# A change to a kernel

A Trainium2 kernel in raw Bass. Each change is traced through the code before it is run; then its result is given, and at the end why.

## The inputs

From the reference program:

~~~python
D_MODEL = 1024
BATCH = 1
SEQ = 512
DEPTH = 1
CHUNK = 64
Q_BLOCK = 128
MEM_TOKENS = 256
D_MIX = D_MODEL
RWKV_HEAD = 64
RWKV_WIDTH = D_MIX // 2
RWKV_HEADS = RWKV_WIDTH // RWKV_HEAD
DECAY_LORA = 64
AAA_LORA = 64
GATE_LORA = 128
RWKV_COLS = 3 * RWKV_WIDTH + DECAY_LORA + AAA_LORA + GATE_LORA
GN_EPS = 64e-5
DIFF_WIDTH = D_MIX - RWKV_WIDTH
DIFF_HEADS = 4
DIFF_VDIM = DIFF_WIDTH // DIFF_HEADS
DIFF_QKDIM = DIFF_VDIM // 2
DIFF_COLS = 3 * DIFF_WIDTH
D_IN_TOTAL = RWKV_COLS + DIFF_COLS
MEM_HEADS = 4
MEM_HEAD_DIM = D_MODEL // MEM_HEADS
D_FF = 4 * D_MODEL
RMS_EPS = 1e-5
NEG_INF = -1e30
DEPTH_2 = 2
HEAD_DIM = 128
EPS = 1e-6
N_HEADS_A = 4
A_WIDTH = N_HEADS_A * HEAD_DIM
IDX_HEADS = 8
IDX_DIM = 64
IDX_TOPK_MAX = 256
N_HEADS_B = 4
GLA_DK = 64
GLA_DV = 128
GLA_GATE_RANK = 16
GLA_TAU = 16.0
B_WIDTH = N_HEADS_B * GLA_DV
N_HEADS_C = 8
C_WIDTH = N_HEADS_C * HEAD_DIM
SB_QBLOCK = 128
ROPE_THETA = 500000.0
ROPE_FRACTION = 4
D_FF_2 = 4 * D_MODEL
def setup_inputs(seed=0):
    out = dict(first_inputs(seed))
    for name, value in second_inputs(seed + 1).items():
        if name != "x":
            out[name + "_2"] = value
    return out
def setup_inputs(seed=0):
    import zlib
    import numpy as np
    out = dict(_drawn_inputs(seed))
    spreads = {}
    factors = {'a0': 2.705,
     'k_k': 2.719,
     'lnx_b': 4.222,
     'norm_mem_w': 6.081,
     'norm_src_w': 4.614,
     'gq_a_2': 8.0,
     'gk_a_2': 8.0,
     'g_gla_2': 6.909,
     'gq_c_2': 8.0,
     'gk_c_2': 8.0}
    for name, (base, spread) in spreads.items():
        noise = np.random.default_rng([zlib.crc32(name.encode()), seed]).standard_normal(out[name].shape)
        drawn = base * np.exp(spread * noise) if base else spread * noise
        out[name] = __import__('jax').numpy.asarray(drawn.astype(out[name].dtype))
    for name, factor in factors.items():
        out[name] = (out[name] * factor).astype(out[name].dtype)
    return out
~~~

## The kernel

This version passes the check below. Parts that the changes do not touch are left out, as marked.

~~~python
from contextlib import ExitStack
import math
import numpy as np
import concourse.bass as bass
from concourse import mybir
F32 = mybir.dt.float32
F32R = mybir.dt.float32r
ACT = mybir.ActivationFunctionType
ALU = mybir.AluOpType
AX = mybir.AxisListType
LN_EXP = "natural_log_exp_and_others"
P = 128
S = 512
KT = 8
TT = S // P
# ... lines 16 to 51 left out
VECS = [("norm_mix", 8), ("norm_mem", 8), ("norm_src", 8), ("norm_mlp", 8), ("norm_final", 8),
        ("g_mix0", 8), ("g_ffn0", 8), ("g_mix1", 8), ("g_ffn1", 8),
        ("mu", 14), ("w0", 4), ("a0", 4), ("k_k", 4), ("k_a", 4), ("r_k", 4), ("lnx_w", 4), ("lnx_b", 4),
        ("lam", 4), ("subln", 1), ("gq_a", 1), ("gk_a", 1), ("gq_c", 1), ("gk_c", 1), ("g_gla", 1),
# ... lines 56 to 121 left out
        self.sems, self.own, self.n, self.latest = sems, own, {}, None
    def inc(self, name=None):
        name = name or self.own
        self.n[name] = self.n.get(name, 0) + 1
        self.latest = (self.sems[name], self.n[name])
        return self.sems[name], 1
def build(nc, x_d, mem_d, w_d, c_d, v_d, out_d):
    ctx = ExitStack()
    with ctx:
# ... lines 131 to 139 left out
        HN, (HNR,) = sb_both("HN", [P, KT, S])
# ... lines 141 to 144 left out
        AR, AR_PARTS = sb_both("AR", [P, NA, S])
# ... lines 146 to 148 left out
        PB = [ctx.enter_context(nc.psum_tensor(f"PB{i}", [P, S], F32)) for i in range(8)]
        names = ["w_used", "w_round", "w_split", "x_hi", "x_lo", "vt_ev", "vt_tr", "hid_sq", "hid_hi", "half_h", "act_step",
                 "dve_step", "stage", "mem_in", "c_in", "c_rest", "v_in", "stored", "norm_h", "norm_sq", "norm_acc", "norm_ms",
                 "norm_rs", "norm_out", "sq_used", "fin_sq", "fin_used", "fin_rs1", "fin_ms2", "fin_rs2", "rs_ab", "rs_tok", "rs_tok_ev",
                 "ev_act", "ev_dve", "c_ev", "lora_in", "kk_sq", "bonus_in", "prep_mm", "prep_act", "prep_dve", "sig_ready",
                 "kkln_in", "kk_rs", "cs_ready", "exp_ready", "exp_used", "lam_in", "lam_mm", "lam_exp", "sc_mm", "sc_max",
                 "sc_exp", "prob", "tr_mm", "tr_ev", "pv_mm", "o_ev", "on_sq", "on_mm", "on_rs", "on_out", "ch_in", "ch_tr",
                 "ch_trev", "tu_mm", "tu_in", "aq_mm", "aq_ev", "bq_mm", "bq_ev", "l_in", "lv_x", "lv_xev", "lv_tu", "lv_tev",
                 "lv_uev", "p1_mm", "p1_ev", "ta_mm", "ta_ev", "w1_mm", "w1_ev", "g_ev", "sa_mm", "ys_mm",
# ... lines 158 to 164 stand in the diff
        slot_loaded = [ctx.enter_context(nc.semaphore(f"slot_loaded{i}")) for i in range(RING)]
        def cst(name, a=0, b=None):
            o, n = CO[name]
            return C[:, o + a:o + (n if b is None else b)]
        def vec(name, a=0, b=None):
            o, n = VO[name]
            return V[:, o + a:o + (n if b is None else b)]
# ... lines 172 to 185 left out
        STEPS = {"diff": [(h, t) for h in range(4) for t in range(TT)],
                 "mem": [(h, t) for h in range(4) for t in range(TT)],
                 "A": [(h, t) for h in range(4) for t in range(TT)],
                 "C": [(h, t) for h in range(8) for t in range(TT)]}
# ... lines 190 to 213 left out
        AQ_, BQ_, TU_, X_, L_ = ((41, 43), (45, 47), (49, 21), 51, (52, 53))
        TOKA, TOKB, TOKK, TOKV = ([pk(a, 1, 128) for a in ab] for ab in ((54, 63), (55, 56), (57, 58), (59, 60)))
# ... lines 216 to 229 left out
        SPLITS = {"mix": [53, 54, 55, 56, 57, 59, 60, 58], "src": None, "out": range(24, 32), "mem": range(24, 32),
                  "mo": range(0, 8), "mlp0": range(48, 56), "ab": [34, 56, 57, 58, 59, 60, 61, 62],
                  "oab": range(18, 26), "mlp1": range(40, 48), "c": range(48, 56), "oc": range(8, 16),
                  "mlp2": range(40, 48)}
        ORDER = {"oab": (4, 5, 6, 7, 0, 1, 2, 3)}
# ... lines 235 to 237 left out
        def x_full(x, k):
            return MN[:, k, :] if x == "src" else MO[:, k, :] if x == "mo" else CQ[:, k, :] if x == "oc" else HN[:, k, :]
# ... lines 240 to 244 left out
        IQ, IK, MISC = AR[:, 0:4, :], AR[:, 4, :], AR[:, 47, :]
        QA, KA, VA = AR[:, 6:10, :], AR[:, 10:14, :], AR[:, 14:18, :]
        GQ, GK, GV, OG = AR[:, 18:20, :], AR[:, 20:22, :], AR[:, 22:26, :], AR[:, 26:30, :]
# ... lines 248 to 250 left out
        FLN, RS1, FMS, RSAB = AR[:, 41, :], AR[:, 42, :], AR[:, 43, :], AR[:, 63, :]
# ... lines 252 to 254 left out
        GQE, GKE, ATT = AR[:, 48:50, :], AR[:, 50:52, :], AR[:, 52:56, :]
# ... lines 256 to 258 left out
        GSQ = AR[:, 44:48, :]
# ... lines 260 to 265 left out
        VT = {"diff": 0, "mem": 4, "ab": 12, "c": 20}
        EV2 = 50
        EV3 = EV2 + 13
        QK_AT, V_AT = range(10, 26, 2), range(11, 26, 2)
        EVD = {i: n + 1 for n, i in enumerate([*range(5, 10), *QK_AT, *range(26, 30)])}
# ... lines 271 to 273 left out
        INDEX_STEPS = [(t, h) for t in range(1, TT) for h in range(8)]
# ... lines 275 to 307 left out
                    pool.wait_ge(sems["w_used"], u - 1)
# ... lines 309 to 314 left out
        def _(act):
# ... lines 316 to 321 left out
            def f(out, in_, func, **k):
                return act.activation(out, in_, func, **k)
# ... lines 324 to 335 left out
            def round_plane(x, k):
                f(x_hi(x, k), x_full(x, k), ACT.Copy).then_inc(*A.inc("x_hi"))
# ... lines 338 to 343 left out
                act.wait_ge(sems["w_used"], UNIT[name] + i + 1)
# ... lines 345 to 363 left out
            for p in range(4):
                act.wait_ge(sems["prep_mm"], p + 1)
                f(SIG[:, p, :], PB[4 + p][:, :], ACT.Sigmoid, bias=vec("w0", p, p + 1)).then_inc(*A.inc("prep_act"))
            for p in range(4):
                act.wait_ge(sems["prep_mm"], 4 + p + 1)
                f(AG[:, p, :], PB[4 + p][:, :], ACT.Sigmoid, bias=vec("a0", p, p + 1)).then_inc(*A.inc("prep_act"))
# ... lines 370 to 405 left out
            for i in range(len(steps) + PIPE + 2):
# ... lines 407 to 418 left out
                if 0 <= j < len(steps) and steps[j][1] == TT - 1:
# ... lines 420 to 425 left out
                if 0 <= j < len(steps) and steps[j][1] == TT - 1:
# ... lines 427 to 443 left out
            def y_evict(t):
                act.wait_ge(sems["y_mm"], t + 1)
                for c in range(2):
                    o = t * P + 64 * c
                    f(HN[:, 0:4, o:o + 64], PB[5 + c][:, 0:256].rearrange("p (a n) -> p a n", n=64), ACT.Copy).then_inc(*A.inc("y_ev"))
            for n in range(4):
                tokens_ev(0, n, (7, 3, 7, 5)[n])
            for t in range(TT):
# ... lines 452 to 471 left out
            y_evict(TT - 1)
            act.dma_start(MT, mem_d).then_inc(sems["mem_in"], 16)
            act.preload_act_table_set("natural_log")
            for p in range(4):
                act.wait_ge(sems["gn_c"], p + 1)
                f(SIG[:, p, :], HN[:, p, :], ACT.Square).then_inc(*A.inc("gn_sq"))
# ... lines 478 to 515 left out
            for i in range(len(steps) + PIPE):
# ... lines 517 to 524 left out
                if i >= PIPE:
# ... lines 526 to 529 left out
                    if t == TT - 1:
                        act.wait_ge(sems["o_ev"], i - PIPE + 1)
                        round_plane("mo", 2 * h)
                        round_plane("mo", 2 * h + 1)
                if i % 2 and i < 12:
                    mem_query(2 + i // 2)
            split_residual(N_MLP, "mlp0", lambda k: vec("norm_mlp", k, k + 1), RL, ACC)
# ... lines 537 to 546 left out
            for k in range(KT):
                act.wait_ge(sems["norm_h"], RES[N_FINAL] + k + 1)
                f(x_hi("ab", k), H[:, k, :], ACT.Copy, scale=GFM[:, k:k + 1]).then_inc(*A.inc("x_hi"))
# ... lines 550 to 552 left out
                f(FSQ2[:, k % 2, :] if k else ACC2, H[:, k, :], ACT.Square, scale=vec("norm_final", k, k + 1))\
# ... lines 554 to 563 left out
            def token_rs(n):
                act.wait_ge(sems["rs_tok"], n + 1)
                f(RSTOK, PB[4][:, 0:TT], ACT.Copy).then_inc(*A.inc("rs_tok_ev"))
                act.wait_ge(*A.latest)
            def scaled_tokens(dst, bank):
                for t in range(TT):
                    ins = f(dst[:, tile(t)], PB[bank][:, tile(t)], ACT.Copy, scale=RSTOK[:, t:t + 1])
                ins.then_inc(*A.inc("ev_act"))
            def head_rstd(j, bank, out, done, nm, nr):
                act.wait_ge(sems[nm], j + 1)
                if j >= 2:
                    act.wait_ge(sems[done], j - 1)
# ... lines 576 to 582 stand in the diff
                    n = V_AT.index(i - 1)
                    act.wait_ge(sems["vt_tr"], VT["ab"] + n + 1)
                    scaled_tokens(v_plane(n), 2)
                if i < 5 or i in V_AT:
                    dst = IQ[:, i, :] if i < 4 else IK if i == 4 else v_plane(V_AT.index(i))
                    act.wait_ge(sems["w_used"], UNIT["i_q"] + i + 1)
                    f(dst, PB[i % 2][:, :], ACT.Copy).then_inc(*A.inc("ev_act" if i < 5 else "vt_ev"))
                if i == 26:
                    for n in range(2):
                        act.wait_ge(sems["ke_tr"], n + 1)
# ... lines 593 to 600 stand in the diff
                        f(GE[1][:, p, :], GE[0][:, p, :], ACT.Abs).then_inc(*A.inc())
                    act.wait_ge(*A.latest)
                    f(GE[1], GE[1], ACT.Exp, scale=-1.0).then_inc(*A.inc())
                    act.wait_ge(*A.latest)
# ... lines 605 to 612 left out
                if i in QK_AT:
# ... lines 614 to 616 left out
                    act.wait_ge(sems["ev_dve"], EVD[i])
# ... lines 618 to 627 left out
                if i == 12:
                    act.wait_ge(sems["g_ed"], 1)
                    f(GEB, GB, ACT.Exp, scale=1.0 / 16).then_inc(*A.inc("g_eb"))
                    f(GED, GED, ACT.Exp, scale=1.0 / 16).then_inc(*A.inc("g_ede"))
                if i == 28:
                    for h in range(4):
                        act.wait_ge(sems["go_mm"], h + 1)
                        f(GSQ[:, h, :], PB[4 + h][:, :], ACT.Square).then_inc(*A.inc("go_sq"))
            act.preload_act_table_set(LN_EXP)
            for h in range(4):
                act.wait_ge(sems["go_nm"], h + 1)
                f(GSQ[:, h, :], PB[2 + h % 2][:, :], ACT.Ln, scale=1.0 / P, bias=sc("eps2")).then_inc(*A.inc("go_ln"))
# ... lines 640 to 648 stand in the diff
                if i < len(steps):
                    w = (steps[i][1] + 1) * P
                    act.wait_ge(sems["sc_max"], b + i + 1)
                    if i >= 2:
                        act.wait_ge(sems["tr_mm"], b + i - 1)
                    f(APR[:, i % 2, 0:w], PB[i % 2][:, 0:w], ACT.Exp, bias=nmax(i), accum_out=psum_of(i))\
# ... lines 655 to 660 stand in the diff
                    f(HN[:, h, tile(t)], PB[3 + (i - PIPE) % 2][:, 0:P], ACT.Copy).then_inc(*A.inc("o_ev"))
                    if t == TT - 1:
                        act.wait_ge(sems["o_ev"], 16 + i - PIPE + 1)
                        round_plane("oab", h)
            split_residual(N_FFN0, "mlp1", lambda k: vec("g_ffn0", k, k + 1), RL, ACC)
            rstd(N_FFN0, "eps2")
            mlp(1)
            split_residual(N_MIX1, "c", lambda k: vec("g_mix1", k, k + 1), RL, ACC)
# ... lines 669 to 683 left out
            for r in C_ROUNDS:
# ... lines 685 to 689 left out
                    act.wait_ge(sems["sc_mm"], b + i + 1)
# ... lines 691 to 724 left out
                    act.wait_ge(sems["w_used"], UNIT["c_in"] + c_unit(r // 2, 2) + 1)
# ... lines 726 to 730 left out
                if r >= 3:
# ... lines 732 to 734 left out
                    if t == 2:
                        act.wait_ge(sems["o_ev"], 32 + r - 2)
                        round_plane("oc", h)
            split_residual(N_FFN1, "mlp2", lambda k: vec("g_ffn1", k, k + 1), RL, ACC)
# ... lines 739 to 741 left out
        def _(dve):
# ... lines 743 to 748 left out
            def tt(out, a, b, op):
                return dve.tensor_tensor(out, a, b, op)
            def stt(out, a, scalar, b, op0, op1):
                return dve.scalar_tensor_tensor(out, a, scalar, b, op0, op1)
# ... lines 753 to 762 left out
            def rest(x, k, n=None):
                dve.wait_ge(sems["x_hi"], SPLIT_NO[x] * KT + (k if n is None else n) + 1)
                tt(x_lo(x, k), x_full(x, k), x_hi(x, k).bitcast(F32), ALU.subtract).then_inc(*D.inc("x_lo"))
            def scale_out(n, src, w, width=S, x=None):
                dve.wait_ge(sems["norm_rs"], RS_DONE[n])
                for k in range(KT):
                    stt(x_full(x, k) if x else src(k), src(k), vec(w, k, k + 1), RS[:, 0:width], ALU.mult, ALU.mult)\
                        .then_inc(*D.inc("norm_out"))
                if x:
                    for k in range(KT):
                        rest(x, k)
            def residual(n, unit, bank, per=1):
                for k in range(KT):
                    dve.wait_ge(sems["w_used"], UNIT[unit] + per * (k + 1))
# ... lines 777 to 782 left out
            def split_residual(n, unit, bank, x, w, sq, acc, per=1):
                base = SPLIT_NO[x] * KT
                for k in range(KT + 1):
                    if k < KT:
                        dve.wait_ge(sems["w_used"], UNIT[unit] + per * (k + 1))
                        tt(H[:, k, :], H[:, k, :], PB[bank(k)][:, :], ALU.add).then_inc(*D.inc("norm_h"))
                    if k:
                        dve.wait_ge(sems["x_hi"], base + k)
                        stt(x_lo(x, k - 1), H[:, k - 1, :], w(k - 1), x_hi(x, k - 1).bitcast(F32), ALU.mult, ALU.subtract)\
# ... lines 792 to 797 left out
            def hidden(n, half):
                done = 32 * n + 16 * half
                up = UNIT[f"up{n}{'ab'[half]}"]
                if half == 0:
                    dve.wait_ge(sems["norm_rs"], RS_DONE[RSN[n]])
                for j in range(17):
                    if j < 16:
                        dve.wait_ge(sems["w_used"], up + j + 1)
                        if done + j >= 2:
                            dve.wait_ge(sems["mlp_a"], done + j - 1)
                        stt(RL[:, j % 2, :], PB[j % 4][:, :], 0.0, RS, ALU.max, ALU.mult).then_inc(*D.inc("relu"))
# ... lines 809 to 815 left out
                    dve.wait_ge(sems["w_used"], UNIT[f"down{n}a"] + 2 * (k + 1))
# ... lines 817 to 822 left out
            tt(LAMP, vec("lam", 0, 2), vec("lam", 2, 4), ALU.mult).then_inc(*D.inc("lam_in"))
            ts(SUBW, vec("subln"), 0.8, None, ALU.mult).then_inc(*D.inc())
            ts(KA1, vec("k_a"), -1.0, 1.0, ALU.mult, ALU.add).then_inc(*D.inc())
            tt(GFM, vec("norm_final"), vec("g_mix0"), ALU.mult).then_inc(*D.inc())
# ... lines 827 to 835 left out
            def shift(m, name=None):
# ... lines 837 to 840 left out
                stt(cur, TMP[:, m % 2, :], vec("mu", m, m + 1), cur, ALU.mult, ALU.add).then_inc(*D.inc(name))
# ... lines 842 to 846 left out
            for p in range(4):
                ts(KK[:, p, :], PX[:, K0 + p, 1:PW], vec("k_k", p, p + 1), None, ALU.mult).then_inc(*D.inc())
# ... lines 849 to 853 left out
            for p in range(4):
                dve.wait_ge(sems["prep_act"], 4 + p + 1)
                ts(TMP[:, p % 2, :], AG[:, p, :], vec("k_a", p, p + 1), KA1[:, p:p + 1], ALU.mult, ALU.add).then_inc(*D.inc())
# ... lines 857 to 859 left out
                stt(BON[:, p, :], PX[:, R0 + p, 1:PW], vec("r_k", p, p + 1), PX[:, K0 + p, 1:PW], ALU.mult, ALU.mult)\
# ... lines 861 to 886 left out
            for i in range(len(steps) + PIPE + 2):
                if i < len(steps):
                    w = (steps[i][1] + 1) * P
                    dve.wait_ge(sems["sc_mm"], i + 1)
                    banks = [PB[4 + 2 * (i % 2)], PB[5 + 2 * (i % 2)]]
                    for pb in banks:
                        tt(pb[:, w - 64:w], pb[:, w - 64:w], cst("chunk_bias"), ALU.add).then_inc(*D.inc())
                    dve.wait_ge(*D.latest)
                    for m, pb in enumerate(banks):
                        rd(nmax(i, m), pb[:, 0:w], ALU.max, negate=True).then_inc(*D.inc("sc_max" if m else None))
                j = i - 1
                if 0 <= j < len(steps):
                    w = (steps[j][1] + 1) * P
                    dve.wait_ge(sems["sc_exp"], 2 * (j + 1))
# ... lines 901 to 906 left out
                    stt(PR1[:, j % 2, 0:w], PR1[:, j % 2, 0:w], recip(j, 0), PR2[:, j % 2, 0:w], ALU.mult, ALU.add)\
                        .then_inc(*D.inc("prob"))
                j = i - PIPE - 1
                if 0 <= j < len(steps) and steps[j][1] == TT - 1:
                    h = steps[j][0]
                    dve.wait_ge(sems["on_rs"], h + 1)
                    stt(HN[:, 4 + h, :], PB[2 + h % 2][:, :], SUBW, OLN, ALU.mult, ALU.mult).then_inc(*D.inc("on_out"))
# ... lines 914 to 924 left out
            def decays(t):
                ech = ECH[:, :, 2 * t:2 * t + 2].unsqueeze(3).to_broadcast([P, 4, 2, 64])
                for src, dst in ((AG[:, :, tile(t)], BP), (PX[:, K0:K0 + 4, 1 + t * P:1 + (t + 1) * P], KP)):
                    tt(dst.rearrange("p a (c n) -> p a c n", n=64), src.rearrange("p a (c n) -> p a c n", n=64), ech, ALU.mult)\
                        .then_inc(*D.inc("ch_in"))
            def masked(t, name, plane, banks, mask):
                dve.wait_ge(sems[name + "_mm"], t + 1)
                for q in range(2):
                    tt(quads(AR[:, plane + q, :], 2), quads(PB[banks[q]][:, :], 2), pair_mask(mask), ALU.mult)\
                        .then_inc(*D.inc(name + "_ev"))
            def first_inverse(t):
                dve.wait_ge(sems["tu_mm"], t + 1)
                dst = [AR[:, TU_[t % 2]:TU_[t % 2] + 2, 256 * q:256 * q + 256].rearrange("p k (e n) -> p k e n", n=64) for q in range(2)]
                for q in range(2):
                    tt(dst[q], quads(PB[5 + q][:, :], 2), pair_mask("m_low0"), ALU.mult).then_inc(*D.inc())
                dve.wait_ge(*D.latest)
                for q in range(2):
                    tt(dst[q], eye24, dst[q], ALU.subtract).then_inc(*D.inc("tu_in"))
# ... lines 943 to 972 left out
            for t in range(TT):
# ... lines 974 to 1001 left out
            for p in range(4):
                dve.wait_ge(sems["gn_mm"], p + 1)
                stt(HN[:, p, :], PB[p][:, :], -1.0 / 64, HN[:, p, :], ALU.mult, ALU.add).then_inc(*D.inc("gn_c"))
# ... lines 1005 to 1008 left out
            for p in range(4):
                dve.wait_ge(sems["gn_rs"], p + 1)
                stt(HN[:, p, :], HN[:, p, :], vec("lnx_w", p, p + 1), SIG[:, p, :], ALU.mult, ALU.mult).then_inc(*D.inc())
            dve.wait_ge(*D.latest)
            for p in range(4):
                stt(HN[:, p, :], HN[:, p, :], vec("lnx_b", p, p + 1), BON[:, p, :], ALU.add, ALU.add).then_inc(*D.inc())
            dve.wait_ge(*D.latest)
            for p in range(4):
                tt(HN[:, p, :], HN[:, p, :], GT[:, p, :], ALU.mult).then_inc(*D.inc("mix_out"))
            for k in range(KT):
                rest("out", k)
# ... lines 1020 to 1022 left out
            for i in range(len(steps) + 1):
                if i < len(steps):
                    dve.wait_ge(sems["sc_mm"], BASE["mem"] + i + 1)
# ... lines 1026 to 1028 left out
                    dve.wait_ge(sems["sc_exp"], EXPB["mem"] + j + 1)
# ... lines 1030 to 1033 left out
                if j >= 0 and steps[j][1] == TT - 1:
                    rest("mo", 2 * steps[j][0])
                    rest("mo", 2 * steps[j][0] + 1)
            rest("mo", 6)
            rest("mo", 7)
            split_residual(N_MLP, "mem_o", lambda k: k % 4, "mlp0", lambda k: vec("norm_mlp", k, k + 1), RL, ACC)
            mlp(0)
            base = SPLIT_NO["ab"] * KT
            for k in range(KT + 1):
                if k < KT:
                    dve.wait_ge(sems["w_used"], UNIT["down0b"] + 2 * (k + 1))
                    tt(H[:, k, :], H[:, k, :], PB[6 + k % 2][:, :], ALU.add).then_inc(*D.inc("norm_h"))
                if k:
                    dve.wait_ge(sems["x_hi"], base + k)
                    stt(x_lo("ab", k - 1), H[:, k - 1, :], GFM[:, k - 1:k], x_hi("ab", k - 1).bitcast(F32), ALU.mult, ALU.subtract)\
# ... lines 1049 to 1060 left out
            tt(RSAB, RS1, FLN, ALU.mult).then_inc(*D.inc("rs_ab"))
            dve.wait_ge(*D.latest)
            tt(COSI, cst("cos_i"), RSAB, ALU.mult).then_inc(*D.inc())
            tt(SINI, cst("sin_i"), RSAB, ALU.mult).then_inc(*D.inc())
            dve.wait_ge(*D.latest)
            ts(GQS, vec("gq_a"), P ** -0.5, None, ALU.mult).then_inc(*D.inc())
            ts(GCS, vec("gq_c"), P ** -0.5, None, ALU.mult).then_inc(*D.inc())
            def rope(j):
                cos, sin = (COSI, SINI) if j < 5 else (cst("cos_a"), cst("sin_a"))
                x = rope_plane(j)
                dve.wait_ge(sems["rope_mm"], j + 1)
                tt(T1, PB[3][:, :], sin, ALU.mult).then_inc(*D.inc())
                tt(x, x, cos, ALU.mult).then_inc(*D.inc())
                dve.wait_ge(*D.latest)
                tt(x, x, T1, ALU.add).then_inc(*D.inc("rope_ev"))
            def evict(i):
                dst, s_ = ((MISC, 1.0) if i == 5 else (GQ[:, i - 6, :], 0.125) if i < 8 else (GK[:, i - 8, :], 1.0) if i < 10 else
                           (rope_plane(5 + QK_AT.index(i)), 1.0) if i in QK_AT else (OG[:, i - 26, :], 1.0))
                dve.wait_ge(sems["w_used"], UNIT["i_q"] + i + 1)
                stt(dst, PB[i % 2][:, :], s_, RSAB, ALU.mult, ALU.mult).then_inc(*D.inc("ev_dve"))
            def final_scale(k):
                stt(H[:, k, :], H[:, k, :], vec("norm_final", k, k + 1), RS1, ALU.mult, ALU.mult).then_inc(*D.inc())
            for j in range(5):
                if j >= 3:
                    evict(2 + j)
                rope(j)
                if j < 4:
# ... lines 1088 to 1093 left out
            evict(7)
            for p in range(2):
                dve.wait_ge(sems["gate_mm"], p + 1)
                ts(GE[0][:, p, :], PB[4 + p][:, :], vec("b_gate", p, p + 1), None, ALU.add).then_inc(*D.inc("gate_in"))
            dve.wait_ge(sems["gate_ln"], 1)
            stt(GB, GE[0], 0.0, GE[1], ALU.min, ALU.subtract).then_inc(*D.inc())
# ... lines 1100 to 1104 left out
            def rel(l, dst):
                s = LEVELS[l]
                g = GB.rearrange("p a (g n) -> p (a g) n", n=2 * s)
                tt(dst.rearrange("p a (g n) -> p (a g) n", n=2 * s), g, g[:, :, s - 1:s].to_broadcast([P, 1024 // (2 * s), 2 * s]),
# ... lines 1109 to 1112 left out
            for n, (t, h) in enumerate(INDEX_STEPS):
                w = (t + 1) * P
                if n % 6 == 0 and n < 18:
                    evict(8 + n // 6)
# ... lines 1117 to 1119 left out
                else:
                    dve.wait_ge(*D.latest)
                    stt(SCORE[:, t, 0:w], RLU[:, n % 2, 0:w], IW[:, t, h:h + 1], SCORE[:, t, 0:w], ALU.mult, ALU.add)\
                        .then_inc(*D.inc("idx_acc"))
            dve.wait_ge(*D.latest)
            for t in range(1, TT):
# ... lines 1126 to 1131 left out
            def a_scale(j):
                x = rope_plane(5 + j)
                dve.wait_ge(sems["a_rs"], j + 1)
                stt(x, x, GQS if j < 4 else vec("gk_a"), RA[:, j % 2, :], ALU.mult, ALU.mult).then_inc(*D.inc("a_sc"))
# ... lines 1136 to 1145 left out
            def topk_end(t):
# ... lines 1147 to 1158 left out
                stt(EQ[:, 0:w], WORK[:, 0:w], NGT, EQ[:, 0:w], ALU.is_le, ALU.mult).then_inc(*D.inc())
# ... lines 1160 to 1163 left out
            rounds = [(t, n) for t in range(1, TT) for n in range(16)]
            for i in range(11, 27):
                if i in QK_AT or i == 26:
                    evict(i)
                if i in LEVEL_AT:
                    l = LEVEL_AT[i]
                    mask = cst("gla_mask", 7 * P, 8 * P) if l == 0 else cst("gla_mask", (l - 1) * P, l * P)
                    for x, n in enumerate(LEVEL_ORDER):
                        dve.wait_ge(sems["lvl_mm"], 4 * l + x + 1)
                        if l == 0:
                            dst, src = (v.rearrange("p (a n) -> p a n", n=P) for v in (ATT[:, n, :], PB[4 + n][:, :]))
                            tt(dst, src, mask.unsqueeze(1).to_broadcast([P, 4, P]), ALU.mult).then_inc(*D.inc("lvl_ev"))
                        else:
                            size = LEVELS[l]
                            dst, src = (v.rearrange("p (a g h n) -> p a g h n", a=4, h=2, n=size)[:, :, :, 1, :]
                                        for v in (ATT[:, n, :], PB[4 + n][:, :]))
                            some = mask.bitcast(mybir.dt.uint32).rearrange("p (g h n) -> p g h n", h=2, n=size)[:, :, 1, :]
                            dve.copy_predicated(dst, some.unsqueeze(1).to_broadcast([P, 4, 64 // size, size]), src)\
                                .then_inc(*D.inc("lvl_ev"))
                    if l < 7:
                        dve.wait_ge(sems["lv_e"], l + 1)
                        for dst, src, half in ((GQE, GQ, 1), (GKE, GK, 0)):
                            size = LEVELS[l + 1]
                            d_, s_, e_ = (v if l == 0 else v.rearrange("p a (g h n) -> p (a g) h n", h=2, n=size)[:, :, half, :]
                                          for v in (dst, src, GE[(l + 1) % 2]))
                            tt(d_, s_, e_, ALU.mult).then_inc(*D.inc("lv_in"))
                    else:
                        dve.wait_ge(sems["g_ede"], 1)
                        tt(GKE, GK, GED, ALU.mult).then_inc(*D.inc("ke_in"))
                        tt(GQE, GQ, GEB, ALU.mult).then_inc(*D.inc("ke_in"))
# ... lines 1194 to 1203 left out
            evict(27)
            for t in range(3):
                dve.wait_ge(sems["kv2_mm"], max(t + 1, 2))
                bank, o = (6, 256 * t) if t < 2 else (7, 0)
                dve.wait_ge(sems["g_eb"], 1)
                if t == 0:
                    dve.tensor_copy(GSH[:, 1, :], PB[bank][:, o:o + 256]).then_inc(*D.inc("sh_ev"))
                else:
                    dve.wait_ge(*D.latest)
                    for p in range(2):
                        e = t * P + P - 1
                        stt(GSH[:, t + 1, p * P:(p + 1) * P], GSH[:, t, p * P:(p + 1) * P], GEB[:, p, e:e + 1],
# ... lines 1216 to 1228 stand in the diff
                    h, t = steps[i]
                    w = (t + 1) * P
                    dve.wait_ge(sems["sc_mm"], BASE["A"] + i + 1)
                    pb = PB[i % 2]
# ... lines 1233 to 1238 left out
                if i:
                    j = i - 1
                    w = (steps[j][1] + 1) * P
                    dve.wait_ge(sems["sc_exp"], EXPB["A"] + j + 1)
# ... lines 1243 to 1252 stand in the diff
            mlp(1)
            split_residual(N_MIX1, "down1b", lambda k: 6 + k % 2, "c", lambda k: vec("g_mix1", k, k + 1), RL, ACC, 2)
            steps = STEPS["C"]
            def c_scale(c, h):
                x = (CQ, CK)[c][:, h, :]
                dve.wait_ge(sems["c_rs"], 2 * h + c + 1)
                stt(x, x, (GCS, vec("gk_c"))[c], CRS[:, c, :], ALU.mult, ALU.mult).then_inc(*D.inc("c_sc"))
            def c_evict(c, h):
                dve.wait_ge(sems["w_used"], UNIT["c_in"] + c_unit(h, c) + 1)
                tt((CQ, CK)[c][:, h, :], PB[2 + c][:, :], RS, ALU.mult).then_inc(*D.inc("c_ev"))
            def stick(i):
# ... lines 1264 to 1270 left out
                stt(la, z[:, 0:w], 0.0, nl, ALU.max, ALU.add).then_inc(*D.inc("c_nl"))
# ... lines 1272 to 1281 left out
            for r in C_ROUNDS:
# ... lines 1283 to 1291 left out
                if r >= 5 and r % 2:
                    rest("oc", (r - 5) // 2)
            rest("oc", 7)
            split_residual(N_FFN1, "out_c", lambda k: k % 4, "mlp2", lambda k: vec("g_ffn1", k, k + 1), RL, ACC)
            mlp(2)
            for k in range(KT):
                dve.wait_ge(sems["w_used"], UNIT["down2b"] + 2 * (k + 1))
                tt(H[:, k, :], H[:, k, :], PB[6 + k % 2][:, :], ALU.add).then_inc(*D.inc("norm_h"))
        @block.tensor
        def _(pe):
# ... lines 1302 to 1322 left out
            def first_pair(banks, x, u, width=S):
                def part(n, wi, xi, start=False, stop=False):
                    for k in range(KT):
                        if n == 0 and wi == 0:
                            pe.wait_ge(sems[("x_hi", "x_lo")[xi]], SPLIT_NO[x] * KT + k + 1)
                        ins = pe.matmul(PB[banks[n]][:, 0:width], (WH, WL)[wi][:, (u + n) % 2, tile(k)],
                                        (x_hi, x_lo)[xi](x, k)[:, 0:width], start=start and k == 0, stop=stop and k == KT - 1)
                    return ins
                take(banks[0])
# ... lines 1332 to 1334 left out
                take(banks[1])
                pe.wait_ge(sems["w_split"], u + 2)
                part(1, 1, 0, start=True)
                part(0, 0, 1, stop=True).then_inc(sems["w_used"], 1)
                part(1, 0, 0)
                part(1, 0, 1, stop=True).then_inc(sems["w_used"], 1)
# ... lines 1341 to 1350 left out
            def project(n, bank0, ev, x, first=True, width=S, banks=4, evbase=0, norm=None):
                for m in range(n):
                    u = unit[0]
                    b = (bank0 + m) % banks
                    if first == "unit":
                        if m == 0:
                            first_unit(b, x, u, norm)
                        else:
                            take(b)
                            product(PB[b][:, :], weights(u, u), planes_of(x)).then_inc(*T.inc("w_used"))
                    elif first and m == 0:
                        first_pair((b, (b + 1) % banks), x, u, width)
                    elif not first or m > 1:
                        take(b)
                        product(PB[b][:, 0:width], weights(u, u), planes_of(x, 0, width)).then_inc(*T.inc("w_used"))
                    unit[0] += 1
                    free[b] = (ev, evbase + m + 1)
            def to_tokens(bank, src, n, ev, tiles=TT):
# ... lines 1369 to 1394 left out
                ins.then_inc(sems["w_used"], 1)
                if norm is not None:
                    norm_sum(norm)
            def token_scale():
                take(4)
                for t in range(TT):
                    last = mm(PB[4][:, t:t + 1], (RSAB if unit[0] < UNIT["c_in"] else RS)[:, tile(t)], cst("ident", 0, 1))
# ... lines 1402 to 1413 left out
            project(14, 0, "ev_act", "mix")
            pe.wait_ge(sems["sig_ready"], 1)
            for p in range(4):
                prep(p, vec("dec_aaa_up", p * P, (p + 1) * P)[0:64], PX[0:64, LORA, 1:PW])
            for p in range(4):
                prep(4 + p, vec("dec_aaa_up", p * P, (p + 1) * P)[64:128], PX[64:128, LORA, 1:PW])
            for p in range(4):
                prep(8 + p, vec("g_up", p * P, (p + 1) * P), PX[:, GD, 1:PW])
            project(4, 14, "ev_act", "mix", first=False, evbase=14)
# ... lines 1423 to 1426 left out
            project(4, 18, "ev_act", "mix", first=False, evbase=18)
# ... lines 1428 to 1430 left out
            for m in range(5):
                if m < 4:
                    project(1, 22 + m, "vt_ev", "mix", first=False, evbase=VT["diff"] + m)
# ... lines 1434 to 1436 left out
            for i in range(len(steps) + PIPE + 1):
                j = i - PIPE - 1
                if 0 <= j < len(steps) and steps[j][1] == TT - 1:
# ... lines 1440 to 1632 left out
            for t in range(TT):
# ... lines 1634 to 1678 left out
            for p in range(4):
                mm(PB[p][:, :], cst("bd_ones"), HN[:, p, :]).then_inc(*T.inc("gn_mm"))
# ... lines 1681 to 1689 left out
            project(8, 0, "ev_act", "src", width=MEM, evbase=evb)
            project(8, 0, "norm_h", "out", evbase=RES[N_MEM])
            for m in range(9):
                if m < 8:
                    project(1, m, "vt_ev", "src", first=False, width=MEM, evbase=VT["mem"] + m)
# ... lines 1695 to 1699 left out
            project(2, 6, "ev_act", "mem", evbase=evb + 16, banks=8)
            steps = STEPS["mem"]
            b0 = BASE["mem"]
            for i in range(len(steps) + PIPE):
# ... lines 1704 to 1735 left out
                if i % 2 == 0 and i < 12:
                    project(1, 6 + i // 2 % 2, "ev_act", "mem", first=False, evbase=evb + 18 + i // 2, banks=8)
            project(8, 0, "norm_h", "mo", first="unit", evbase=RES[N_MLP])
            def mlp(n, nxt):
                x = f"mlp{n}"
                for half in range(2):
                    done = 32 * n + 16 * half
                    up, down = UNIT[f"up{n}{'ab'[half]}"], UNIT[f"down{n}{'ab'[half]}"]
                    def up_unit(i, j):
# ... lines 1745 to 1752 left out
                        elif half == 0:
                            take(j)
                        product(PB[j][:, :], w, planes_of(x)).then_inc(sems["w_used"], 1)
# ... lines 1756 to 1760 left out
                    def down_unit(i, m, g):
# ... lines 1762 to 1767 left out
                        elif g == 0 and half:
# ... lines 1769 to 1772 left out
                            .then_inc(sems["w_used"], 1)
# ... lines 1774 to 1786 left out
            def rope_mm(j):
                if j < 5:
                    pe.wait_ge(sems["ev_act"], EV2 + j + 1)
                else:
                    pe.wait_ge(sems["a_sc"], j - 4)
# ... lines 1792 to 1798 stand in the diff
                    project(1, i, "ev_act", "ab", first=False if i else "unit", evbase=EV2 + i, banks=2, norm=N_FINAL)
                else:
                    project(1, i, "ev_dve", "ab", first=False, evbase=EVD[i] - 1, banks=2)
# ... lines 1802 to 1809 stand in the diff
                        last = tr(PB[2][:, tile(t)], MISC[:, tile(t)])
                        if t == TT - 1:
                            last.then_inc(*T.inc("iw_tr"))
                    free[2] = ("iw_ev", 1)
                    for p in range(2):
                        take(4 + p)
                        mm(PB[4 + p][:, :], vec("gate_up", p * P, (p + 1) * P)[0:16], MISC[0:16, :]).then_inc(*T.inc("gate_mm"))
# ... lines 1817 to 1833 left out
                if i in LEVEL_AT:
# ... lines 1835 to 1837 left out
                    else:
                        pe.wait_ge(sems["ev_dve"], EVD[9])
# ... lines 1840 to 1851 left out
                if i - 2 in QK_AT:
                    rope_mm(5 + QK_AT.index(i - 2))
                if i - 1 in V_AT:
                    n = V_AT.index(i - 1)
                    to_tokens(2, lambda t: v_plane(n)[:, tile(t)], VT["ab"] + n, EV2 + 6 + n)
                if i == 26:
                    pe.wait_ge(sems["ke_in"], 2)
                    for n in range(2):
                        take(4 + n)
                        for e in range(4):
                            t, p = 2 * n + e // 2, e % 2
                            last = tr(PB[4 + n][:, tile(e)], GKE[:, p, tile(t)])
                            if e == 3:
                                last.then_inc(*T.inc("ke_tr"))
                        free[4 + n] = ("ke_ev", n + 1)
                if i == 27:
                    pe.wait_ge(sems["ev_act"], EV3)
                    for t in range(3):
                        if t == 0 or t == 2:
                            take(6 + t // 2)
                        pe.wait_ge(sems["ke_ev"], t // 2 + 1)
                        for h in range(4):
# ... lines 1874 to 1876 left out
                            if h == 3:
                                last.then_inc(*T.inc("kv2_mm"))
                    free[6] = free[7] = ("sh_ev", 3)
                if i == 28:
                    for h in range(4):
                        take(4 + h)
                        for t in range(TT):
# ... lines 1884 to 1886 left out
                    pe.wait_ge(sems["sh_ev"], 3)
                    for h in range(4):
                        r = slice(64 * (h % 2), 64 * (h % 2) + 64)
                        for t in range(1, TT):
                            last = mm(PB[4 + h][:, tile(t)], GSH[r, t, P * (h // 2):P * (h // 2) + P], GQE[r, h // 2, tile(t)],
                                      start=False, stop=True, skip_group_check=True)
                            if t == 3:
                                last.then_inc(*T.inc("go_mm"))
                        free[4 + h] = ("go_ev", h + 1)
            for h in range(4):
                pe.wait_ge(sems["go_sq"], h + 1)
                take(2 + h % 2)
                mm(PB[2 + h % 2][:, :], cst("ones"), GSQ[:, h, :]).then_inc(*T.inc("go_nm"))
                free[2 + h % 2] = ("go_ln", h + 1)
# ... lines 1901 to 1903 left out
            for i in range(len(steps) + PIPE):
                if i < len(steps):
                    h, t = steps[i]
                    w = (t + 1) * P
                    b = i % 2
# ... lines 1909 to 1914 stand in the diff
                    take(2)
                    for k in range(steps[j][1] + 1):
                        last = tr(PB[2][:, tile(k)], APR[:, j % 2, tile(k)])
                        if k == steps[j][1]:
# ... lines 1919 to 1931 left out
            project(8, 0, "norm_h", "oab", first="unit", evbase=RES[N_FFN0])
# ... lines 1933 to 1948 left out
            for r in C_ROUNDS:
# ... lines 1950 to 1959 left out
                        mm(PB[b][:, 0:w], CQ[:, h, tile(t)], CK[:, h, 0:w]).then_inc(*T.inc("sc_mm"))
# ... lines 1961 to 1977 left out
                if r % 2 == 0 and hd < 8:
                    project(2, 2, "c_ev", "c", first=False if hd else "unit", evbase=2 * hd, norm=N_MIX1)
                if r % 2 and hd < 8:
                    c_norm(0, hd)
                if r % 2 and 1 <= r <= 15:
                    project(1, 2, "vt_ev", "c", first=False, evbase=VT["c"] + r // 2)
# ... lines 1984 to 1988 left out
            project(8, 0, "norm_h", "oc", first="unit", evbase=RES[N_FFN1])
# ... lines 1990 to 1997 left out
def stream(i):
# ... lines 1999 to 2001 left out
    ab = {}
    o = 0
    for name, n in (("qa", 512), ("ka", 512), ("va", 512), ("iq", 512), ("ik", 64), ("iw", 8),
                    ("qb", 256), ("kb", 256), ("vb", 512), ("g", 16), ("og", 512)):
        ab[name] = w_ab[:, o:o + n]
        o += n
    misc = np.zeros((w_ab.shape[0], P), w_ab.dtype)
    misc[:, 0:16], misc[:, 32:40] = ab["g"], ab["iw"]
    parts = {
# ... lines 2011 to 2014 left out
        "a_q": ab["qa"], "a_k": ab["ka"], "a_v": ab["va"], "i_q": ab["iq"],
        "i_k": np.concatenate([ab["ik"], ab["ik"]], 1), "misc": misc, "b_q": ab["qb"], "b_k": ab["kb"],
        "b_v": ab["vb"], "b_og": ab["og"], "out_ab": i["w_out_ab_2"][0],
        "c_in": np.concatenate([w_c[:, c * 1024 + h * P:c * 1024 + (h + 1) * P] for h, c in c_order], 1), "out_c": i["w_out_c_2"][0]}
    for n, (up, down) in enumerate(((i["w_up"][0], i["w_down"][0]), (i["w_up_2"][0], i["w_down_2"][0]),
                                    (i["w_up_2"][1], i["w_down_2"][1]))):
        f = up.shape[1] // 2
        for half in range(2):
            parts[f"up{n}{'ab'[half]}"] = up[:, half * f:(half + 1) * f]
            parts[f"down{n}{'ab'[half]}"] = down[half * f:(half + 1) * f]
# ... lines 2025 to 2028 left out
def vectors(i):
# ... lines 2030 to 2043 left out
    for name, key in (("w0", "w_decay0"), ("a0", "a0"), ("k_k", "k_k"), ("k_a", "k_a"), ("r_k", "r_k"),
                      ("lnx_w", "lnx_w"), ("lnx_b", "lnx_b"), ("subln", "subln_w"), ("gq_a", "gq_a_2"), ("gk_a", "gk_a_2"),
                      ("gq_c", "gq_c_2"), ("gk_c", "gk_c_2"), ("g_gla", "g_gla_2"), ("b_gate", "b_gate_2")):
# ... lines 2047 to 2071 left out
~~~

## The check

Each version is built for the chip and then run in the instruction-level simulator with its race detector on. The run must end, and the outputs must be finite and agree with the reference within bounds. A version can fail by a data race, a semaphore race, a deadlock, NaN or inf, wrong values, a read of memory that it has not written, or a refusal by the build. The simulator fills memory that was never written with NaN and refuses most reads of bytes that still belong to an earlier tile. The race detector takes semaphore waits and drains, with what follows from them, as order. Queue order serves between TensorE's matmuls and transposes, except in the row-tile case below; on another engine it does not order a compute instruction's write after an earlier compute instruction's read, whatever the distance. It also counts as data races, when nothing orders them, two engines on one PSUM bank and 32-partition quadrant, reads included; two matmuls from different row tiles of one tiling mode into one bank and quadrant; and two Pool instructions in which different Q7 cores both read or both write the same 16 partitions, the cores being counted from each operand's start partition. A wait on an engine's compute instruction covers its earlier compute instructions. Most reads of SBUF or PSUM bytes last written under another tensor's name are refused, padding included.

## Change 1, to the kernel above

~~~diff
--- before.py
+++ after.py
@@ -158,7 +158,7 @@
                  "sa_ev", "gu_mm", "y_mm", "y_ev", "gn_mm", "gn_c", "gn_sq", "gn_ln", "gn_rs", "mix_out", "relu", "mlp_a",
                  "rope_mm", "rope_ev", "iw_tr", "iw_ev", "gate_mm", "gate_in", "gate_ln", "gb_ready", "idx_mm", "idx_r",
                  "idx_acc", "a_sq", "a_mm", "a_rs", "a_sc", "lv_d", "lv_e", "lv_in", "lvl_mm", "lvl_ev", "g_eb", "g_ed",
-                 "gla_out", "g_ede", "ke_in", "ke_tr", "ke_ev", "kv2_mm", "sh_ev", "go_mm", "go_sq", "go_nm", "go_ln", "go_rs",
+                 "og_act", "gla_out", "g_ede", "ke_in", "ke_tr", "ke_ev", "kv2_mm", "sh_ev", "go_mm", "go_sq", "go_nm", "go_ln", "go_rs",
                  "go_ev", "c_sq", "c_nm", "c_rs", "c_sc", "c_rln", "c_abs", "c_exp", "c_l", "c_nl", "c_la", "c_prob"]
         sems = {n: ctx.enter_context(nc.semaphore(n)) for n in names}
         x_in = [ctx.enter_context(nc.semaphore(f"x_in{i}")) for i in range(KT // 2)]
@@ -576,7 +576,10 @@
                 f(out, PB[bank][:, :], ACT.Ln, scale=1.0 / P, bias=sc("eps2")).then_inc(*A.inc())
                 act.wait_ge(*A.latest)
                 f(out, out, ACT.Exp, scale=-0.5).then_inc(*A.inc(nr))
-            for i in range(30):
+            def gate(i):
+                act.wait_ge(sems["ev_dve"], EVD[i])
+                f(OG[:, i - 26, :], OG[:, i - 26, :], ACT.Silu).then_inc(*A.inc("og_act"))
+            for i in range(29):
                 if i == 10:
                     token_rs(0)
                 if i - 1 in V_AT:
@@ -593,8 +596,7 @@
                         f(GKT[:, 2 * n:2 * n + 2, :], PB[4 + n][:, :].rearrange("p (t n) -> p t n", n=256), ACT.Copy)\
                             .then_inc(*A.inc("ke_ev"))
                 if i >= 26:
-                    act.wait_ge(sems["ev_dve"], EVD[i])
-                    f(OG[:, i - 26, :], OG[:, i - 26, :], ACT.Silu).then_inc(*A.inc())
+                    gate(i)
                 if i == 7:
                     for p in range(2):
                         act.wait_ge(sems["gate_in"], p + 1)
@@ -640,9 +642,6 @@
             act.wait_ge(*A.latest)
             for h in range(4):
                 f(GSQ[:, h, :], GSQ[:, h, :], ACT.Exp, scale=-0.5).then_inc(*A.inc("go_rs"))
-            for h in range(4):
-                act.wait_ge(sems["gla_out"], h + 1)
-                round_plane("oab", 4 + h)
             steps = STEPS["A"]
             b = BASE["A"]
             for i in range(len(steps) + PIPE):
@@ -655,6 +654,12 @@
                         .then_inc(*A.inc("sc_exp"))
                 if 2 <= i < len(steps) + 2:
                     tr_evac("A", i - 2, steps[i - 2][1] + 1, 2)
+                if i == 2:
+                    gate(29)
+                if i == 3 or i == 4:
+                    for h in (2 * i - 6, 2 * i - 5):
+                        act.wait_ge(sems["gla_out"], h + 1)
+                        round_plane("oab", 4 + h)
                 if i >= PIPE:
                     h, t = steps[i - PIPE]
                     act.wait_ge(sems["pv_mm"], b + i - PIPE + 1)
@@ -1216,13 +1221,13 @@
                             PB[bank][:, o + p * P:o + (p + 1) * P], ALU.mult, ALU.add)\
                             .then_inc(*D.inc("sh_ev" if p else None))
             evict(28)
-            evict(29)
-            for h in range(4):
+            def gla_norm(h):
                 dve.wait_ge(sems["go_rs"], h + 1)
-                stt(HN[:, 4 + h, :], PB[4 + h][:, :], vec("g_gla"), GSQ[:, h, :], ALU.mult, ALU.mult).then_inc(*D.inc("go_ev"))
-            dve.wait_ge(*D.latest)
-            for h in range(4):
-                tt(HN[:, 4 + h, :], HN[:, 4 + h, :], OG[:, h, :], ALU.mult).then_inc(*D.inc("gla_out"))
+                stt(GSQ[:, h, :], PB[4 + h][:, :], vec("g_gla"), GSQ[:, h, :], ALU.mult, ALU.mult).then_inc(*D.inc("go_ev"))
+            def gla_gate(h):
+                dve.wait_ge(sems["go_ev"], h + 1)
+                dve.wait_ge(sems["og_act"], h + 1)
+                tt(HN[:, 4 + h, :], GSQ[:, h, :], OG[:, h, :], ALU.mult).then_inc(*D.inc("gla_out"))
             steps = STEPS["A"]
             for i in range(len(steps) + 1):
                 if i < len(steps):
@@ -1243,10 +1248,19 @@
                     dve.reciprocal(recip(j), psum_of(j)).then_inc(*D.inc())
                     dve.wait_ge(*D.latest)
                     ts(APR[:, j % 2, 0:w], APR[:, j % 2, 0:w], recip(j), None, ALU.mult).then_inc(*D.inc("prob"))
+                if i == 1:
+                    for h in range(4):
+                        gla_norm(h)
+                if i == 2:
+                    evict(29)
+                    for h in range(3):
+                        gla_gate(h)
+                if i == 3:
+                    gla_gate(3)
                 j = i - PIPE - 1
-                if i < 4:
-                    rest("oab", 4 + i, i)
-                elif j >= 0 and steps[j][1] == TT - 1:
+                if 4 <= i < 8:
+                    rest("oab", i, i - 4)
+                if j >= 0 and steps[j][1] == TT - 1:
                     rest("oab", steps[j][0], 4 + steps[j][0])
             rest("oab", 3, 7)
             split_residual(N_FFN0, "out_ab", lambda k: k % 4, "mlp1", lambda k: vec("g_ffn0", k, k + 1), RL, ACC)
@@ -1792,7 +1806,7 @@
                 take(3)
                 mm(PB[3][:, :], cst("rope_i" if j < 5 else "rope_a"), rope_plane(j)).then_inc(*T.inc("rope_mm"))
                 free[3] = ("rope_ev", j + 1)
-            for i in range(30):
+            for i in range(29):
                 if i in V_AT:
                     project(1, i, "vt_ev", "ab", first=False, evbase=VT["ab"] + V_AT.index(i), banks=2)
                 elif i < 5:
@@ -1802,8 +1816,8 @@
                 if i == 10:
                     pe.wait_ge(sems["rs_ab"], 1)
                     token_scale()
-                if 2 <= i < 7:
-                    rope_mm(i - 2)
+                if 3 <= i < 8:
+                    rope_mm(i - 3)
                 if i == 7:
                     pe.wait_ge(sems["ev_dve"], EVD[5])
                     for t in range(TT):
@@ -1909,6 +1923,8 @@
                     take(b)
                     mm(PB[b][:, 0:w], QA[:, h, tile(t)], KA[:, h, 0:w]).then_inc(*T.inc("sc_mm"))
                     free[b] = ("sc_exp", EXPB["A"] + i + 1)
+                if i == 1:
+                    project(1, 3, "ev_dve", "ab", first=False, evbase=EVD[29] - 1, banks=8)
                 if 2 <= i < len(steps) + 2:
                     j = i - 2
                     pe.wait_ge(sems["prob"], b0 + j + 1)
~~~

### Trace

1. The hunks, in order.
- Names: adds semaphore `og_act`.
- ACT: `gate(i)` is defined (Silu on `OG[i-26]`, increments `og_act`). The loop goes to 29 trips, so gate(29) leaves it.
- ACT: the four `round_plane("oab", 4+h)` before attention A go. Inside attention come gate(29) at i=2 and rounds at i=3 and 4.
- DVE: evict(29) and the GLA output move into the attention loop. The normed value goes to `GSQ` (AR 44..47), the gated one to HN 4..7.
- DVE: `rest("oab", 4+n, n)` moves from i=0..3 to i=4..7, and `elif` becomes `if`.
- PE: 29 trips. Rope matmuls move from i=2..6 to 3..7. The unit 29 projection goes to attention i=1, bank argument 3, banks=8.

2. Semaphore `og_act`. It has one writer, ACT, with gates 26, 27, 28, 29 giving 1, 2, 3, 4. DVE waits `og_act >= h+1`, so head h needs gate 26+h. Each count has one meaning. Gate i waits `EVD[i]`: the list has 5 entries 5..9, 8 in QK_AT, then 26..29, so EVD[26]=14 and EVD[29]=17. DVE evicts 26, 27, 28, 29 in that order, which matches.

3. Activation table. Silu at i=2 falls between Exp calls after `preload_act_table_set(LN_EXP)`. The Trainium skill's ScalarE page says a back-end pass puts a load before each activation that needs one, so the printed facts give a cost here and no wrong result.

4. Rope shift. PE i=5 projects unit 5 and runs rope_mm(2); i=6 runs rope_mm(3); i=7 runs rope_mm(4). DVE order is rope 0, 1, 2, evict 5, rope 3, evict 6, rope 4, evict 7. Unit 7 takes bank 1, freed by evict(5) (ev_dve 1), which needs only rope_mm(2). Unit 8 takes bank 0, freed by evict(6), which needs rope_mm(3) from i=6. `take(3)` for rope_mm(4) waits rope_ev 4. No cycle appears.

5. GLA output. DVE i=1: `stt(GSQ[h], PB[4+h], g_gla, GSQ[h])` waits go_rs h+1, written by ACT's Exp, which ran before ACT's attention loop. Its inputs are one PSUM and one SBUF tensor, and it writes in place element by element. The gate waits go_ev h+1, which covers the same-engine read after write, and og_act. PB[4] is next taken for pv, through `free[4] = ("go_ev", 1)`, met at DVE i=1. Whether another buffer shares AR 44..47 during attention stands in left-out lines.

6. Could the rounds hang? ACT i=3 waits gla_out 2, from DVE i=2. ACT i=4 waits gla_out 4, from DVE i=3. DVE i=3 needs og_act 4, from ACT i=2, which needs evict(29) at DVE i=2. DVE i=2 needs sc_mm 3 and sc_exp 2, both from earlier trips. The `rest` at DVE i=4 waits x_hi base+1, from ACT i=3. The `x_hi` order stays 4, 5, 6, 7, then 0, as `ORDER` says. No loop closes on these edges.

7. Unit 29 on PE. `b = (bank0 + m) % banks` gives (3+0)%8 = 3. `take(3)` waits the last owner, go_ln 4, so the write is safe. The product goes into `PB[3]`, then w_used rises to UNIT["i_q"]+30, and `free[3]` becomes ("ev_dve", 17).

8. Which bank does evict(29) read? The printed body, untouched by the diff, is `stt(dst, PB[i % 2][:, :], s_, RSAB, ...)`. For i=29 that is PB[1]. The projection is in PB[3]. Before the change the loop's `banks=2` placed unit 29 in bank 1, so the two agreed; now they differ.

9. What is in PB[1] at DVE i=2? Attention step 1 (h=0, t=1) wrote columns 0..255 with scores; the rest is left from unit 27. OG[3] therefore receives score data times RSAB, whatever the timing. No line copies PB[3] to OG[3].

10. Is that read ordered with PE's next write of PB[1]? Step 3 (t=3, w=512) writes all of PB[1]. Its `take(1)` waits `sc_exp` EXPB+2, the exp of step 1. DVE waits for that same value for j=1 and only afterwards issues its reciprocal, the `ts` into APR and evict(29). So the same increment releases PE's matmul and DVE's path to the read. PE's printed wait at i=2 is on prob b0+1, from DVE i=1, also before the evict. The wait on prob b0+2 follows the step 3 matmul inside trip 3, and that increment too precedes the evict. The evict's own ev_dve 17 is awaited only by bank 3's next taker and by gate(29).

11. Does bank 3's next taker come before the step 3 matmul? pv step 0 uses PB[3] at i=PIPE. The value of PIPE is in left-out lines. The code keeps `2 <= i < len(steps) + 2` for the transposes apart from `i >= PIPE`, which points to PIPE above 2. With 3, pv follows the step 3 scores in trip 3, so `take(3)` comes too late and the read and the write of PB[1] are unordered. With 2, `take(3)` at i=2 would order them and only wrong values would remain.

12. Other accesses to PB[1]. ACT's exp of step 1 precedes the evict through sc_exp. ACT's exp of step 3 waits sc_max from DVE i=3, after the evict. The conflict between engines is with TensorE alone: a VectorE read beside a TensorE write on one bank and every quadrant, which the PSUM page lists as a collision.

13. Weighing. The evict reads the wrong bank on every schedule. The full-width PB[1] read has no line ordering it before the step 3 matmul when PIPE is 3, and the detector would meet that during the run, ahead of any comparison of outputs. Wrong values would come second, as the result if PIPE were 2. The forecast is a data race on PB[1].

Verdict before the run: it fails with a data race (chance of passing: 3 in 100).

### Result

The version failed with a data race.

~~~text
PsumBankConflict: PSUM bank conflict (core 0): DVE READ(PB1) and the earlier PE WRITE(PB1) both use PSUM bank 1, partitions 0-31, and nothing orders them: the earlier instruction is PE instruction #6327 and engine DVE is only synchronized with PE instructions through #6325.
Prior Instruction I-14325 :  PE Matmult wait:S[sc_exp]>=50 out=[dt.float32@PB1_set:[[512, 128], [1, 512]]] in=[dt.float32@AR_set+5120:[[32768, 128], [1, 512]], dt.float32@AR_set+3456:[[32768, 128], [1, 128]]] start_tensor_calc=True stop_tensor_calc=True tile_size=(128, 128) tile_position=(0, 0)  update:S[sc_mm]++1
Current Instruction I-6516 : DVE TensorScalarPtr wait:S[w_used]>=160 out=[dt.float32@AR_set+14848:[[32768, 128], [1, 512]]] in=[dt.float32@PB1_set:[[512, 128], [1, 512]], 1, dt.float32@AR_set+32256:[[32768, 128], [1, 512]]] op0=AluOpType.mult reverse0=False op1=AluOpType.mult reverse1=False apply_transpose=False is_tensor_scalar_addr=False is_scalar_tensor_tensor=True is_tensor_tensor_scan=False negate_second_output=False  update:S[ev_dve]++1
~~~

## Trying a fix

Steps 8 to 11 found this fault. DVE I-6516, at w_used 160, reads PB1 for OG[3]. PE I-14325, the step 3 score matmul at sc_exp 50, writes PB1. The repair tried here makes evict(29) read PB[3], where the change deliberately put the projection.

~~~diff
--- before.py
+++ after.py
@@ -1083,5 +1083,5 @@
                            (rope_plane(5 + QK_AT.index(i)), 1.0) if i in QK_AT else (OG[:, i - 26, :], 1.0))
                 dve.wait_ge(sems["w_used"], UNIT["i_q"] + i + 1)
-                stt(dst, PB[i % 2][:, :], s_, RSAB, ALU.mult, ALU.mult).then_inc(*D.inc("ev_dve"))
+                stt(dst, PB[3 if i == 29 else i % 2][:, :], s_, RSAB, ALU.mult, ALU.mult).then_inc(*D.inc("ev_dve"))
             def final_scale(k):
                 stt(H[:, k, :], H[:, k, :], vec("norm_final", k, k + 1), RS1, ALU.mult, ALU.mult).then_inc(*D.inc())
~~~

The eviction now reads the bank that w_used 160 announces, and free[3] makes the next taker of PB[3] wait for ev_dve 17, so both the race and the wrong operand go. No count changes. The remaining risk is a fault hidden so far: left-out aliases of the GSQ planes, or of the "ab" split planes, which unit 29 now reads after attention has begun. The printed waits show no cycle, so a pass is more likely than not. Chance of passing: 82 in 100.

The patched version passed the check.

The run confirms that reading PB[3] for unit 29 removes the reported conflict and gives values within bounds, in the simulator only, since the patched version was not run on a chip. It cures the fault with no added wait and gives up no part of the change. The other place to mend is the projection: keep `PB[i % 2]` and pass bank argument 1. That version was not run. The aliasing risk in the forecast concerned left-out lines, and the run met no such fault.

## Why change 1 failed

The rule is in the message and on the Trainium skill's PSUM page: accesses of two engines to one bank and quadrant must be ordered. Before the change, `banks=2` put unit 29 in the bank that `evict` reads, with `ev_dve` as its release. On a chip, overlapping accesses would raise PSUM_COLLISION with wrong read data, and OG[3] would get score data on every schedule.

The trace in hindsight. The forecast was right. Steps 7 and 8 decided it by setting bank 3 against `PB[i % 2]`; step 10 showed that the same `sc_exp` increment releases both sides. One detail of step 6 is false: DVE i=2 needs sc_mm 3, which comes from PE's own trip 2 (the step 2 scores), and only sc_exp 2 comes from an earlier trip. That matmul precedes trip 2's wait on prob, so still no loop closes.

Step 11 rested on a guess at PIPE, whose value is not printed. A `take(3)` before the step 3 matmul, as PIPE 2 would give, would have ordered the pair, so the reported conflict rules out 2. Step 5's doubt about other users of planes 44 to 47, and step 3's Silu between Exp calls, are settled for the simulator by the patched version, which passed.

To carry over. When a change moves a projection to another PSUM bank, recompute the bank index in its evict as well as in its producer. Then check which wait orders that read before the next write of the bank it really reads.
